# A change to a kernel

A Trainium2 kernel in Tile for eight cores. Each change is traced through the code before it is run; then its result is given, and at the end why.

## The inputs

From the reference program:

~~~python
D_MODEL = 1024
BATCH = 1
SEQ = 256
DEPTH = 1
CHUNK = 64
N_META = 16
POOL_WIDTH = 512
POOL_WINDOWS = (2, 4, 8, 16)
POOL_GROUPS = len(POOL_WINDOWS)
POOL_GROUP_DIM = POOL_WIDTH // POOL_GROUPS
POOL_OUT_DIM = D_MODEL // POOL_GROUPS
CONV_WIDTH = 512
CONV_KERNEL = 31
N_BRANCHES = 2
IN_COLS = POOL_WIDTH + 2 * CONV_WIDTH + N_BRANCHES * D_MODEL
N_EXPERTS = 32
TOP_K = 4
D_EXPERT = D_MODEL
SWIGLU_LIMIT = 7.0
SWIGLU_ALPHA = 1.702
MOE_BLOCK = 256
RMS_EPS = 1e-5
LN_EPS = 1e-5
kernel_name = "hybrid_pool_conformerconv_moe_block"
_drawn_inputs = setup_float32
def setup_float32(seed: int = 0) -> dict:
    key = jax.random.key(0)
    ks = jax.random.split(key, 24)
    f32 = jnp.float32
    n = lambda k, s, sc: jax.random.normal(k, s, f32) * sc
    L_ = DEPTH
    return {
        "x": n(ks[0], (BATCH, SEQ, D_MODEL), 1.0),
        "meta_tokens": n(ks[1], (N_META, D_MODEL), 1.0),
        "norm_mix_g": 1.0 + n(ks[2], (L_, D_MODEL), 0.05),
        "w_in": n(ks[3], (L_, D_MODEL, IN_COLS), D_MODEL ** -0.5),
        "b_in": n(ks[4], (L_, IN_COLS), 0.02),
        "w_pool_grp": n(ks[5], (L_, POOL_GROUPS, POOL_GROUP_DIM, POOL_OUT_DIM), POOL_GROUP_DIM ** -0.5),
        "pool_scale": 1.0 + n(ks[6], (L_, D_MODEL), 0.1),
        "w_dwconv": n(ks[7], (L_, CONV_KERNEL, CONV_WIDTH), CONV_KERNEL ** -0.5),
        "b_dwconv": n(ks[8], (L_, CONV_WIDTH), 0.02),
        "conv_ln_g": 1.0 + n(ks[9], (L_, CONV_WIDTH), 0.05),
        "conv_ln_b": n(ks[10], (L_, CONV_WIDTH), 0.02),
        "w_pw2": n(ks[11], (L_, CONV_WIDTH, D_MODEL), CONV_WIDTH ** -0.5),
        "b_pw2": n(ks[12], (L_, D_MODEL), 0.02),
        "w_out": n(ks[13], (L_, D_MODEL, D_MODEL), D_MODEL ** -0.5),
        "norm_ffn_g": 1.0 + n(ks[14], (L_, D_MODEL), 0.05),
        "router_w": n(ks[15], (L_, D_MODEL, N_EXPERTS), D_MODEL ** -0.5),
        "router_b": n(ks[16], (L_, N_EXPERTS), 0.01),
        "w_gate_up": n(ks[17], (L_, N_EXPERTS, D_MODEL, 2 * D_EXPERT), D_MODEL ** -0.5),
        "b_gate_up": n(ks[18], (L_, N_EXPERTS, 2 * D_EXPERT), 0.02),
        "w_down": n(ks[19], (L_, N_EXPERTS, D_EXPERT, D_MODEL), D_EXPERT ** -0.5),
        "b_down": n(ks[20], (L_, N_EXPERTS, D_MODEL), 0.02),
        "norm_final_g": 1.0 + n(ks[21], (D_MODEL,), 0.05),
    }
def setup_float32(seed=0):
    import zlib
    import numpy as np
    out = dict(_drawn_inputs(seed))
    spreads = {}
    factors = {'b_gate_up': 5.768, 'b_down': 6.568}
    for name, (base, spread) in spreads.items():
        noise = np.random.default_rng([zlib.crc32(name.encode()), seed]).standard_normal(out[name].shape)
        drawn = base * np.exp(spread * noise) if base else spread * noise
        out[name] = __import__('jax').numpy.asarray(drawn.astype(out[name].dtype))
    for name, factor in factors.items():
        out[name] = (out[name] * factor).astype(out[name].dtype)
    return out
def setup_inputs():
    return {k: jnp.asarray(v).astype(jnp.bfloat16) for k, v in setup_float32(0).items()}
~~~

## The kernel

This version passes the check below.

~~~python
import concourse.bass as bass
from concourse import mybir
BF = mybir.dt.bfloat16
F32 = mybir.dt.float32
HF = mybir.dt.float16
ALU = mybir.AluOpType
ACT = mybir.ActivationFunctionType
AX = mybir.AxisListType
C8 = ("core_a", "core_b", "hbm")
RG = [list(range(8))]
D = 1024
NM = 16
L = 272
NE = 4
CAP = 64
EPS = 1e-5
def input_shard_spec():
    return {
        "w_pool_grp": (None, ("core_a", "core_b"), None, "hbm"),
        "pool_scale": (None, C8),
        "w_dwconv": (None, None, C8),
        "b_dwconv": (None, C8),
        "w_pw2": (None, None, C8),
        "b_pw2": (None, C8),
        "w_out": (None, C8, None),
        "w_gate_up": (None, C8, None, None),
        "b_gate_up": (None, C8, None),
        "w_down": (None, C8, None, None),
        "b_down": (None, C8, None),
    }
def kernel(tc, ins, outs):
    nc = tc.nc
    out = outs[0]
    pid = nc.partition_id()
    def sync_dep(later, earlier, why):
        tc.add_manual_dep(
            later.ins, earlier.ins.name,
            mybir.DependencyInfo(mybir.DependencyClass.Sync, mybir.DependencyReason.DATA),
            reason=why)
    def after(later, earlier):
        tc.add_manual_dep(
            later.ins, earlier.ins.name,
            mybir.DependencyInfo(mybir.DependencyClass.NoSync, mybir.DependencyReason.DATA),
            reason="issue order")
    import contextlib
    with contextlib.ExitStack() as st:
        cst = st.enter_context(tc.tile_pool(name="cst", bufs=1))
        wp = st.enter_context(tc.tile_pool(name="wp", bufs=2))
        wpc = st.enter_context(tc.tile_pool(name="wpc", bufs=1))
        est = contextlib.ExitStack()
        sb = est.enter_context(tc.tile_pool(name="sb", bufs=1))
        c_all = cst.tile([128, 8, 128], HF, name="c_all")
        recv1 = cst.tile([128, 2048], HF, name="recv1")
        hn_all = cst.tile([128, 8, 256], HF, name="hn_all")
        g_all = cst.tile([128, 2, 32], F32, name="g_all")
        recv2 = cst.tile([128, 2048], HF, name="recv2")
        o_all = cst.tile([128, 8, 256], BF, name="o_all")
        ones = cst.tile([128, 128], BF, name="ones")
        nc.vector.memset(ones[:], 1.0)
        ident = cst.tile([128, 128], BF, name="ident")
        nc.gpsimd.affine_select(ident[:], ones[:], pattern=[[-1, 128]], base=0, channel_multiplier=1,
                                compare_op=ALU.is_equal, fill=0.0)
        identh = cst.tile([128, 128], HF, name="identh")
        nc.vector.tensor_copy(identh[:], ident[:])
        tri = cst.tile([128, 128], BF, name="tri")
        nc.gpsimd.affine_select(tri[:], ones[:], pattern=[[1, 128]], base=0, channel_multiplier=-1,
                                compare_op=ALU.is_gt, fill=0.0)
        iota1 = cst.tile([128, CAP], F32, name="iota1")
        nc.gpsimd.iota(iota1[:], pattern=[[1, CAP]], base=1, channel_multiplier=0,
                       allow_small_or_imprecise_dtypes=True)
        nhalf = cst.tile([128, 4], F32, name="nhalf")
        nc.vector.memset(nhalf[:], -0.5)
        eps1 = cst.tile([128, 1], F32, name="eps1")
        nc.vector.memset(eps1[:], EPS)
        warm = cst.tile([128, 4], F32, name="warm")
        nc.scalar.activation(warm[:], nhalf[:], ACT.Sigmoid)
        xt = [sb.tile([128, D], BF, name=f"x{i}") for i in range(2)]
        xm = sb.tile([NM, D], BF, name="xm")
        w_in = sb.tile([128, 8, 512], BF, name="w_in")
        wi = ins["w_in"][0].rearrange("(k p) n -> p k n", p=128)
        rows = sb.tile([64, 128], BF, name="rows")
        b5 = sb.tile([1, 512], BF, name="b5")
        grp = pid // 2
        nc.sync.dma_start(out=xt[0][:], in_=ins["x"][0, 0:128, :])
        nc.sync.dma_start(out=xt[1][:], in_=ins["x"][0, 128:256, :])
        nc.sync.dma_start(out=xm[:], in_=ins["meta_tokens"][:, :])
        nc.sync.dma_start(out=w_in[:, :, 128:192], in_=wi[:, :, bass.ds(512 + pid * 64, 64)])
        nc.sync.dma_start(out=w_in[:, :, 192:256], in_=wi[:, :, bass.ds(1024 + pid * 64, 64)])
        nc.sync.dma_start(out=w_in[:, :, 0:128], in_=wi[:, :, bass.ds(grp * 128, 128)])
        nc.sync.dma_start(out=w_in[:, :, 256:384], in_=wi[:, :, bass.ds(1536 + pid * 128, 128)])
        nc.sync.dma_start(out=w_in[:, :, 384:512], in_=wi[:, :, bass.ds(2560 + pid * 128, 128)])
        nc.vector.memset(rows[:], 0.0)
        nc.scalar.dma_start(out=rows[0:8, :], in_=ins["norm_mix_g"][0].rearrange("(r c) -> r c", c=128))
        nc.scalar.dma_start(out=rows[32:47, :], in_=ins["w_dwconv"][0, 0:30, :].rearrange("(r two) c -> r (two c)", two=2))
        nc.scalar.dma_start(out=rows[47:48, 0:64], in_=ins["w_dwconv"][0, 30:31, :])
        bi = ins["b_in"]
        nc.scalar.dma_start(out=b5[:, 128:256].rearrange("o (a c) -> o a c", a=2),
                            in_=bi[:, 512:1536].rearrange("o (a c) -> o a c", a=2)[:, :, bass.ds(pid * 64, 64)])
        nc.scalar.dma_start(out=b5[:, 0:128], in_=bi[:, bass.ds(grp * 128, 128)])
        nc.scalar.dma_start(out=b5[:, 256:512].rearrange("o (a c) -> o a c", a=2),
                            in_=bi[:, 1536:3584].rearrange("o (a c) -> o a c", a=2)[:, :, bass.ds(pid * 128, 128)])
        nc.gpsimd.dma_start(out=rows[16:17, :], in_=ins["pool_scale"][:, :])
        nc.gpsimd.dma_start(out=rows[17:18, :], in_=ins["b_pw2"][:, :])
        nc.gpsimd.dma_start(out=rows[8:16, :], in_=ins["norm_ffn_g"][0].rearrange("(r c) -> r c", c=128))
        bdw = sb.tile([1, 64], BF, name="bdw")
        nc.gpsimd.dma_start(out=bdw[:], in_=ins["b_dwconv"][:, :])
        w_pool = sb.tile([128, 128], BF, name="w_pool")
        nc.gpsimd.dma_start(out=w_pool[:], in_=ins["w_pool_grp"][0, 0])
        wgu = ins["w_gate_up"]
        wdn = ins["w_down"]
        gu_t, dn_t = [], []
        prev = []
        def load_gu(e, pool):
            g_l = []
            for k in range(8):
                t_ = pool.tile([128, 2048], BF, name=f"gu{k}", tag=f"gu{k}")
                g_l.append(t_)
                i_ = nc.sync.dma_start(out=t_[:], in_=wgu[0, e, k * 128:(k + 1) * 128, :])
                if len(prev) >= 3:
                    sync_dep(i_, prev[-3], "pace")
                prev.append(i_)
            gu_t.append(g_l)
        def load_dn(e, pool):
            d_l = []
            for k in range(4):
                t_ = pool.tile([128, 2048], BF, name=f"dn{k}", tag=f"dn{k}")
                if e < NE - 1:
                    src = wdn[0, e, k * 256:(k + 1) * 256, :].rearrange("(a p) n -> p a n", p=128)
                    t_ = t_[:].rearrange("p (a n) -> p a n", a=2)
                else:
                    src = wdn[0, e, :, k * 256:(k + 1) * 256].rearrange("(a p) n -> p a n", p=128)
                    t_ = t_[:].rearrange("p (a n) -> p a n", a=8)
                d_l.append(t_)
                for a in (slice(0, 4), slice(4, 8)) if (e, k) == (NE - 1, 3) else (slice(None),):
                    i_ = nc.sync.dma_start(out=t_[:, a], in_=src[:, a])
                    sync_dep(i_, prev[-3], "pace")
                    prev.append(i_)
            dn_t.append(d_l)
        for e in range(2):
            load_gu(e, wp)
            load_dn(e, wp)
        load_gu(2, wpc)
        sel = cst.tile([128, 2, 32], HF, name="sel")
        nc.vector.memset(sel[:], 0.0)
        for t in range(2):
            with nc.allow_low_precision("0/1 sums"):
                nc.vector.tensor_reduce(out=sel[:, t, t * 16:(t + 1) * 16],
                                        in_=ident[:].rearrange("p (r j) -> p j r", r=8), axis=AX.X, op=ALU.add)
        identf = cst.tile([128, 128], F32, name="identf")
        nc.vector.tensor_copy(identf[:], ident[:])
        m4 = cst.tile([128, 128], F32, name="m4")
        id32 = cst.tile([128, 32], F32, name="id32")
        nc.vector.tensor_reduce(out=id32[:], in_=ident[:].rearrange("p (q j) -> p j q", q=4), axis=AX.X, op=ALU.add)
        for q in range(4):
            nc.vector.tensor_copy(m4[:, q * 32:(q + 1) * 32], id32[:])
        ident2 = cst.tile([128, 64], BF, name="ident2")
        nc.vector.tensor_tensor(ident2[:], ident[:, 0:64], ident[:, 64:128], op=ALU.add)
        ptab = cst.tile([128, 8, 4], F32, name="ptab")
        nc.vector.memset(ptab[:], 0.0)
        for g, w in enumerate((2, 4, 8, 16)):
            nc.vector.memset(ptab[:, 2 * g:2 * g + 2, g:g + 1], 1.0 / w)
        pcoef = cst.tile([128, 4], F32, name="pcoef")
        nc.vector.tensor_copy(pcoef[:], ptab[:, bass.ds(pid, 1), :].rearrange("p a g -> p (a g)"))
        with tc.collective(replica_groups=RG, shared_outs=[c_all[:], recv1[:], hn_all[:], g_all[:], recv2[:], o_all[:]],
                           sems=7) as cc:
            s_c, s_r1, s_hn, s_g, s_f, s_f3, s_o = cc.sems
            with tc.psum_pool(name="psA", bufs=8) as pp:
                def bank(dt=F32):
                    n = 512 if dt == F32 else 1024
                    return pp.tile([128, n], dt, name="bank", tag="bank")
                pr_ps = bank(BF)
                nc.tensor.transpose(pr_ps[:, 0:64], rows[:], ident[0:64, 0:64])
                cols = cst.tile([128, 64], F32, name="cols")
                nc.vector.tensor_copy(cols[:], pr_ps[:, 0:64])
                g_mix = lambda k: cols[:, k:k + 1]
                g_ffn = lambda k: cols[:, 8 + k:9 + k]
                onel = sb.tile([1, L], BF, name="onel")
                nc.vector.memset(onel[:], 1.0)
                ss = sb.tile([128, 3], F32, name="ss")
                nc.vector.memset(ss[:], 1.0)
                junk = sb.tile([128, D], BF, name="junk", tag="tA0")
                junk2 = sb.tile([128, D], BF, name="junk2", tag="tA1")
                nc.scalar.activation(junk[:], xt[0][:], ACT.Square, accum_out=ss[:, 0:1])
                nc.vector.scalar_tensor_tensor(out=junk2[:], in0=xt[1][:], scalar=1.0, in1=xt[1][:], op0=ALU.mult,
                                               op1=ALU.mult, accum_out=ss[:, 1:2])
                junk3 = sb.tile([NM, D], BF, name="junk3", tag="tC")
                nc.scalar.activation(junk3[:], xm[:], ACT.Square, accum_out=ss[0:NM, 2:3])
                rs = sb.tile([128, 3], F32, name="rs")
                nc.vector.tensor_scalar(rs[:], ss[:], 1.0 / D, EPS, op0=ALU.mult, op1=ALU.add)
                pow_i = nc.gpsimd.tensor_tensor(rs[:], rs[:], nhalf[:, 0:3], op=ALU.pow)
                wdiag = sb.tile([128, 16, 64], BF, name="wdiag")
                wd_i = nc.gpsimd.tensor_tensor(
                    wdiag[:], ident2[:].unsqueeze(1).to_broadcast([128, 16, 64]),
                    cols[:, 32:48].unsqueeze(2).to_broadcast([128, 16, 64]), op=ALU.mult)
                after(wd_i, pow_i)
                def pool_dma(**kw):
                    after(nc.gpsimd.dma_start(**kw), wd_i)
                w_pw2 = sb.tile([128, 4, 128], BF, name="w_pw2")
                pool_dma(out=w_pw2[:], in_=ins["w_pw2"][0].rearrange("(p k) n -> p k n", k=4))
                lnp = sb.tile([128, 8], BF, name="lnp")
                pool_dma(out=lnp[:, 0:4], in_=ins["conv_ln_g"][0].rearrange("(p k) -> p k", k=4))
                pool_dma(out=lnp[:, 4:8], in_=ins["conv_ln_b"][0].rearrange("(p k) -> p k", k=4))
                lnf = sb.tile([128, 8], F32, name="lnf")
                nc.gpsimd.tensor_copy(lnf[:], lnp[:])
                w_out = sb.tile([128, D], BF, name="w_out")
                pool_dma(out=w_out[:], in_=ins["w_out"][0])
                xown = sb.tile([32, D], BF, name="xown")
                xv = ins["x"][0].rearrange("(t q) d -> t q d", t=2)
                pool_dma(out=xown[:], in_=xv[:, bass.ds(pid * 16, 16), :])
                rw = sb.tile([128, 8, 32], BF, name="rw")
                pool_dma(out=rw[:], in_=ins["router_w"][0].rearrange("(p k) n -> p k n", k=8))
                gfr = sb.tile([128, 8], BF, name="gfr")
                pool_dma(out=gfr[:], in_=ins["norm_ffn_g"][0].rearrange("(p k) -> p k", k=8))
                rb = sb.tile([1, 32], BF, name="rb")
                pool_dma(out=rb[:], in_=ins["router_b"][:, :])
                bgu = cst.tile([9, NE, 2, 128], BF, name="bgu")
                for gi in range(2):
                    nc.vector.memset(bgu[:, :, gi, :], float(gi))
                pool_dma(out=bgu[0:8], in_=ins["b_gate_up"][0].rearrange("e (g m p) -> m e g p", g=2, p=128))
                bdn = cst.tile([NE, D], BF, name="bdn")
                pool_dma(out=bdn[:], in_=ins["b_down"][0])
                gfin = sb.tile([4, 256], BF, name="gfin")
                pool_dma(out=gfin[:], in_=ins["norm_final_g"].rearrange("(q f) -> q f", q=4))
                e8 = cst.tile([9, 8, 64], BF, name="e8")
                nc.vector.memset(e8[:], 1.0)
                nc_e8 = nc.gpsimd.affine_select(e8[0:8], e8[0:8], pattern=[[-1, 8], [0, 64]], base=0,
                                                channel_multiplier=1, compare_op=ALU.is_equal, fill=0.0)
                q4 = cst.tile([4, 4, 32], BF, name="q4")
                nc_q4 = nc.gpsimd.affine_select(q4[:], ones[0:4, :].rearrange("a (b c) -> a b c", b=4), pattern=[[-1, 4], [0, 32]], base=0,
                                        channel_multiplier=1, compare_op=ALU.is_equal, fill=0.0)
                after(nc_e8, wd_i)
                after(nc_q4, wd_i)
                xs = [sb.tile([128, D], HF, name=f"xs{i}", tag=f"tA{i}") for i in range(2)]
                xsm = sb.tile([NM, D], HF, name="xsm", tag="tC")
                nc.vector.tensor_scalar(xs[0][:], xt[0][:], rs[:, 0:1], None, op0=ALU.mult)
                nc.vector.tensor_scalar(xsm[:], xm[:], rs[0:NM, 2:3], None, op0=ALU.mult)
                nc.vector.tensor_scalar(xs[1][:], xt[1][:], rs[:, 1:2], None, op0=ALU.mult)
                xT = sb.tile([128, 8, L], HF, name="xT", tag="tD")
                for k in range(8):
                    tp = bank(HF)
                    ks = slice(k * 128, (k + 1) * 128)
                    nc.tensor.transpose(tp[:, 0:NM], xsm[:, ks], identh[0:NM, 0:NM])
                    nc.tensor.transpose(tp[:, NM:NM + 128], xs[0][:, ks], identh[:])
                    nc.tensor.transpose(tp[:, NM + 128:L], xs[1][:, ks], identh[:])
                    if k % 2:
                        nc.scalar.activation(xT[:, k, :], tp[:, 0:L], ACT.Copy, scale=g_mix(k))
                    else:
                        nc.vector.tensor_scalar(xT[:, k, :], tp[:, 0:L], g_mix(k), None, op0=ALU.mult)
                def proj(c0, t0):
                    ps = bank()
                    nc.tensor.matmul(ps[:, 0:L - t0], b5[:, c0:c0 + 128], onel[:, t0:L], start=True, stop=False)
                    for k in range(8):
                        nc.tensor.matmul(ps[:, 0:L - t0], w_in[:, k, c0:c0 + 128], xT[:, k, t0:L],
                                         start=False, stop=k == 7)
                    return ps
                ps_vg = proj(128, 0)
                a2 = sb.tile([128, 288], HF, name="a2")
                nc.vector.memset(a2[:], 0.0)
                sg = sb.tile([128, L], F32, name="sg", tag="sg")
                nc.scalar.activation(sg[0:64, :], ps_vg[64:128, 0:L], ACT.Sigmoid)
                nc.vector.tensor_tensor(a2[0:64, 14:14 + L], ps_vg[0:64, 0:L], sg[0:64, :], op=ALU.mult)
                nc.scalar.copy(a2[64:128, 13:13 + L], a2[0:64, 14:14 + L])
                ps_u = proj(0, 0)
                c_ps = bank()
                for t in range(2):
                    o_ = c_ps[:, t * 64:(t + 1) * 64]
                    nc.tensor.matmul(o_, ones[0:1, :], bdw[:], start=True, stop=False)
                    for pr in range(16):
                        k0 = 2 * pr + t * 128
                        nc.tensor.matmul(o_, a2[:, k0:k0 + 128], wdiag[:, pr, :], start=False, stop=pr == 15)
                c_sb = sb.tile([128, 128], HF, name="c_sb")
                nc.vector.tensor_copy(c_sb[:], c_ps[:, 0:128])
                inc = cc.remote_dma_broadcast_einops(c_all[:], c_sb[:], remote_sem=s_c, repeat="R p f -> S p R f")
                cc.wait_inc(s_c, inc, acquire=[c_all[:]])
                rw32 = sb.tile([128, 8, 32], F32, name="rw32")
                nc.gpsimd.tensor_copy(rw32[:], rw[:])
                ps_ga = proj(256, NM)
                ps_gb = proj(384, NM)
                sga = sb.tile([128, 256], F32, name="sga")
                sgb = sb.tile([128, 256], F32, name="sgb")
                nc.scalar.activation(sga[:], ps_ga[:, 0:256], ACT.Sigmoid)
                nc.scalar.activation(sgb[:], ps_gb[:, 0:256], ACT.Sigmoid)
                u = sb.tile([128, L], F32, name="u", tag="u")
                nc.vector.tensor_copy(u[:], ps_u[:, 0:L])
                win = [u]
                for i, w in enumerate((1, 2, 4, 8)):
                    s_ = sb.tile([128, L], F32, name=f"win{i}", tag="win", bufs=3)
                    lo = 2 * w - 1
                    nc.vector.tensor_tensor(s_[:, lo:L], win[-1][:, lo:L], win[-1][:, lo - w:L - w], op=ALU.add)
                    win.append(s_)
                dacc = u
                for g in range(4):
                    n_ = sb.tile([128, 256], HF if g == 3 else F32, name=f"dacc{g}", tag="dacc", bufs=2)
                    nc.vector.scalar_tensor_tensor(out=n_[:], in0=win[g + 1][:, NM:L], scalar=pcoef[:, g:g + 1],
                                                   in1=u[:, NM:L] if g == 0 else dacc[:], op0=ALU.mult,
                                                   op1=ALU.subtract if g == 0 else ALU.add)
                    dacc = n_
                ya_ps = bank()
                nc.tensor.matmul(ya_ps[:, 0:256], w_pool[:], dacc[:], start=True, stop=True)
                m1 = sb.tile([128, 256], F32, name="m1")
                nc.vector.scalar_tensor_tensor(out=m1[:], in0=ya_ps[:, 0:256], scalar=cols[:, 16:17], in1=sga[:],
                                               op0=ALU.mult, op1=ALU.mult)
                st6 = sb.tile([128, 2, 6], F32, name="st6")
                mv = sb.tile([128, 2, 2], F32, name="mv")
                cn = sb.tile([128, 2, 512], HF, name="cn", tag="tA0")
                lrs = sb.tile([128, 2], F32, name="lrs")
                cview = c_all[:].rearrange("p r (t c) -> p t r c", t=2)
                ccop = sb.tile([128, 2, 512], HF, name="ccop", tag="tA1")
                for t in range(2):
                    nc.vector.tensor_copy(ccop[:, t, :].rearrange("p (r c) -> p r c", r=8), cview[:, t])
                    nc.vector.bn_stats(st6[:, t, :], ccop[:, t, :])
                    nc.vector.bn_aggr(mv[:, t, :], st6[:, t, :])
                nc.vector.tensor_scalar(lrs[:], mv[:, :, 1], EPS, None, op0=ALU.add)
                nc.gpsimd.tensor_tensor(lrs[:], lrs[:], nhalf[:, 0:2], op=ALU.pow)
                for t in range(2):
                    nc.vector.tensor_scalar(cn[:, t, :], ccop[:, t, :], mv[:, t, 0:1], lrs[:, t:t + 1],
                                            op0=ALU.subtract, op1=ALU.mult)
                sl = sb.tile([128, 4, 256], HF, name="sl", tag="tC")
                yb_ps = bank()
                for k in range(4):
                    tp = bank(HF)
                    for t in range(2):
                        nc.tensor.transpose(tp[:, t * 128:(t + 1) * 128], cn[:, t, :].rearrange("p (c k) -> p k c", k=4)[:, k, :], identh[:])
                    nc.scalar.activation(sl[:, k, :], tp[:, 0:256], ACT.Silu, scale=lnf[:, k:k + 1], bias=lnf[:, 4 + k:5 + k])
                    nc.tensor.matmul(yb_ps[:, 0:256], w_pw2[:, k, :], sl[:, k, :], start=k == 0, stop=k == 3)
                m2 = sb.tile([128, 256], F32, name="m2", tag="sg")
                nc.vector.scalar_tensor_tensor(out=m2[:], in0=yb_ps[:, 0:256], scalar=cols[:, 17:18], in1=sgb[:],
                                               op0=ALU.add, op1=ALU.mult)
                mixed = sb.tile([128, 256], HF, name="mixed")
                nc.vector.tensor_tensor(mixed[:], m1[:], m2[:], op=ALU.add)
                part1 = sb.tile([128, 2048], HF, name="part1", tag="tD")
                for t in range(2):
                    for h in range(2):
                        ps = bank()
                        nc.tensor.matmul(ps[:], mixed[:, t * 128:(t + 1) * 128], w_out[:, h * 512:(h + 1) * 512],
                                         start=True, stop=True)
                        o_ = part1[:, t * 1024 + h * 512:t * 1024 + (h + 1) * 512]
                        if h:
                            nc.scalar.copy(o_, ps[:])
                        else:
                            nc.vector.tensor_copy(o_, ps[:])
                inc = cc.remote_dma_broadcast_einops(recv1[:], part1[:], remote_sem=s_r1,
                                                     rearrange="R (S j) f -> S (R j) f")
                cc.wait_inc(s_r1, inc, acquire=[recv1[:]])
                gf_ps = bank()
                nc.tensor.matmul(gf_ps[:, 0:256], q4[:].rearrange("a b c -> a (b c)"), gfin[:], start=True, stop=True)
                gfb = cst.tile([128, 256], F32, name="gfb")
                nc.scalar.copy(gfb[:], gf_ps[:, 0:256])
                rb_ps = bank()
                nc.tensor.matmul(rb_ps[0:32, 0:32], ones[0:1, 0:32], rb[:], start=True, stop=True)
                rbb = sb.tile([32, 32], F32, name="rbb")
                nc.vector.tensor_copy(rbb[:], rb_ps[0:32, 0:32])
                hq_ps = bank()
                hT_ps = bank()
                for q in range(4):
                    nc.tensor.matmul(hq_ps[q * 32:(q + 1) * 32, 0:256], ident[0:32, 0:32], xown[:, q * 256:(q + 1) * 256],
                                     start=True, stop=False, tile_position=(0, q * 32), skip_group_check=True)
                for k in range(8):
                    nc.tensor.matmul(hT_ps[:, k * 32:(k + 1) * 32], xown[:].rearrange("r (c k) -> r k c", k=8)[:, k, :], ident[0:32, 0:32],
                                     start=k == 0, stop=False, skip_group_check=True)
                for t in range(2):
                    for q in range(4):
                        nc.tensor.matmul(hq_ps[q * 32:(q + 1) * 32, 0:256], sel[:, t, :],
                                         recv1[:, t * 1024 + q * 256:t * 1024 + (q + 1) * 256],
                                         start=False, stop=t == 1, tile_position=(0, q * 32), skip_group_check=True)
                for t in range(2):
                    for k in range(8):
                        nc.tensor.matmul(hT_ps[:, k * 32:(k + 1) * 32],
                                         recv1[:, t * 1024:(t + 1) * 1024].rearrange("r (c k) -> r k c", k=8)[:, k, :],
                                         sel[:, t, :],
                                         start=False, stop=t == 1, skip_group_check=True)
                hq = cst.tile([128, 256], F32, name="hq")
                nc.vector.tensor_copy(hq[:], hq_ps[:, 0:256])
                ssq = sb.tile([128, 1], F32, name="ssq")
                hjunk = sb.tile([128, 256], BF, name="hjunk")
                nc.scalar.activation(hjunk[:], hq_ps[:, 0:256], ACT.Square, accum_out=ssq[:])
                hgT = sb.tile([128, 8, 32], F32, name="hgT", tag="u")
                nc.vector.tensor_tensor(hgT[:], hT_ps[:, 0:256].rearrange("p (k t) -> p k t", k=8),
                                        gfr[:].unsqueeze(2).to_broadcast([128, 8, 32]), op=ALU.mult)
                sm_ps = bank()
                nc.tensor.matmul(sm_ps[:, 0:1], m4[:], ssq[:], start=True, stop=True)
                hrs = sb.tile([128, 1], F32, name="hrs")
                nc.vector.tensor_scalar(hrs[:], sm_ps[:, 0:1], 1.0 / D, EPS, op0=ALU.mult, op1=ALU.add)
                nc.gpsimd.tensor_tensor(hrs[:], hrs[:], nhalf[:, 0:1], op=ALU.pow)
                hnq = sb.tile([128, 256], HF, name="hnq")
                nc.vector.tensor_scalar(hnq[:], hq[:], hrs[:], None, op0=ALU.mult)
                inc = cc.remote_dma_broadcast_einops(hn_all[:], hnq[:], remote_sem=s_hn,
                                                     repeat="R (i j) f -> S (R j) i f", sizes={"j": 16})
                cc.wait_inc(s_hn, inc, acquire=[hn_all[:]])
                lg_ps = bank()
                for k in range(8):
                    nc.tensor.matmul(lg_ps[0:32, 0:32], hgT[:, k, :], rw32[:, k, :], start=k == 0, stop=k == 7)
                lg = sb.tile([32, 32], F32, name="lg")
                nc.vector.scalar_tensor_tensor(out=lg[:], in0=lg_ps[0:32, 0:32], scalar=hrs[0:32, :], in1=rbb[:],
                                               op0=ALU.mult, op1=ALU.add)
                m8 = sb.tile([32, 8], F32, name="m8")
                nc.vector.max(out=m8[:], in_=lg[:])
                nm = sb.tile([32, 1], F32, name="nm")
                nc.vector.tensor_scalar(nm[:], m8[:, 0:1], -1.0, None, op0=ALU.mult)
                ex = sb.tile([32, 32], F32, name="ex")
                nc.scalar.activation(ex[:], lg[:], ACT.Exp, bias=nm[:])
                exm = sb.tile([32, 32], F32, name="exm")
                es = sb.tile([32, 1], F32, name="es")
                nc.vector.scalar_tensor_tensor(out=exm[:], in0=lg[:], scalar=m8[:, 3:4], in1=ex[:], op0=ALU.is_ge,
                                               op1=ALU.mult, accum_out=es[:])
                nc.vector.reciprocal(es[:], es[:])
                gt = sb.tile([32, 32], F32, name="gt")
                nc.vector.tensor_scalar(gt[:], exm[:], es[:], None, op0=ALU.mult)
                inc = cc.remote_dma_broadcast_einops(g_all[:], gt[:], remote_sem=s_g,
                                                     repeat="R (t j) e -> S (R j) t e", sizes={"j": 16})
                cc.wait_inc(s_g, inc, acquire=[g_all[:]])
            est.close()
            wp3 = st.enter_context(tc.tile_pool(name="wp3", bufs=1, reuse_waits="tile"))
            lt = st.enter_context(tc.tile_pool(name="lt", bufs=1, reuse_waits="tile"))
            load_dn(2, wp3)
            load_gu(3, wp)
            load_dn(3, wp)
            with tc.psum_pool(name="acc", bufs=1) as pacc, tc.psum_pool(name="pf", bufs=1) as pf, \
                    tc.psum_pool(name="psB", bufs=3) as pp:
                def bank(dt=F32):
                    n = 512 if dt == F32 else 1024
                    return pp.tile([128, n], dt, name="bankB", tag="bankB")
                g4 = lt.tile([128, 2, 4], F32, name="g4")
                nc.vector.tensor_copy(g4[:], g_all[:, :, bass.ds(pid * 4, 4)])
                g4b = lt.tile([128, 2, 4], BF, name="g4b")
                nc.vector.tensor_copy(g4b[:], g4[:])
                mk = lt.tile([128, 2, 4], BF, name="mk")
                nc.vector.tensor_scalar(mk[:], g4[:], 0.0, None, op0=ALU.is_gt)
                rk_ps = bank()
                nc.tensor.matmul(rk_ps[:, 0:4], tri[:], mk[:, 0, :], start=True, stop=True)
                nc.tensor.matmul(rk_ps[:, 4:8], tri[:], mk[:, 1, :], start=True, stop=False)
                nc.tensor.matmul(rk_ps[:, 4:8], ones[:], mk[:, 0, :], start=False, stop=True)
                pos = lt.tile([128, 8], F32, name="pos")
                nc.vector.scalar_tensor_tensor(out=pos[:], in0=rk_ps[:, 0:8], scalar=1.0,
                                               in1=mk[:].rearrange("p t e -> p (t e)"), op0=ALU.add, op1=ALU.mult)
                def dispatch(p):
                    pp_ = pos
                    if p:
                        pp_ = lt.tile([128, 8], F32, name="posp")
                        nc.vector.tensor_scalar(pp_[:], pos[:], float(-CAP * p), None, op0=ALU.add)
                    S = lt.tile([128, 8, CAP], HF, name="S")
                    nc.vector.tensor_tensor(S[:], iota1[:].unsqueeze(1).to_broadcast([128, 8, CAP]),
                                            pp_[:].unsqueeze(2).to_broadcast([128, 8, CAP]), op=ALU.is_equal)
                    xg = lt.tile([128, 8, NE * CAP], HF, name="xg")
                    for k in range(8):
                        ps = bank()
                        for t in range(2):
                            q, f = (k // 2), (k % 2) * 128
                            nc.tensor.matmul(ps[:, 0:256], hn_all[:, q * 2 + t, f:f + 128],
                                             S[:, t * 4:(t + 1) * 4, :].rearrange("p e s -> p (e s)"),
                                             start=t == 0, stop=t == 1)
                        if k % 2:
                            nc.scalar.activation(xg[:, k, :], ps[:, 0:256], ACT.Copy, scale=g_ffn(k))
                        else:
                            nc.vector.tensor_scalar(xg[:, k, :], ps[:, 0:256], g_ffn(k), None, op0=ALU.mult)
                    sgT = lt.tile([128, NE, 2, 128], HF, name="sgTp" if p else "sgT")
                    for t in range(2):
                        Sg = lt.tile([128, NE, 2, CAP], HF, name=f"Sg{t}")
                        nc.gpsimd.tensor_tensor(Sg[:, :, 0, :], S[:, t * 4:(t + 1) * 4, :],
                                                g4b[:, t, :].unsqueeze(2).to_broadcast([128, NE, CAP]), op=ALU.mult)
                        nc.gpsimd.tensor_copy(Sg[:, :, 1, :], Sg[:, :, 0, :])
                        ps = bank(HF)
                        for e in range(NE):
                            nc.tensor.transpose(ps[:, e * 128:(e + 1) * 128], Sg[:, e].rearrange("p a s -> p (a s)"),
                                                identh[:])
                        nc.vector.tensor_copy(sgT[:, :, t, :], ps[:, 0:512].rearrange("p (e n) -> p e n", e=NE))
                    return xg, sgT
                xg0, sgT0 = dispatch(0)
                for t in range(2):
                    nc.tensor.matmul(rk_ps[0:1, 8:12], ones[:, 0:1], mk[:, t, :], start=t == 0, stop=t == 1)
                cmax = lt.tile([1, 1], F32, name="cmax")
                nc.vector.tensor_reduce(out=cmax[:], in_=rk_ps[0:1, 8:12], axis=AX.X, op=ALU.max)
                cnt_i = lt.tile([1, 1], mybir.dt.int32, name="cnt_i")
                nc.vector.tensor_copy(cnt_i[:], cmax[:])
                ET = mybir.EngineType
                cnt = nc.values_load(cnt_i[0:1, 0:1], engines=(ET.PE, ET.Activation, ET.DVE, ET.Pool), min_val=0,
                                     max_val=256)
                g4T = lt.tile([4, 2, 128], BF, name="g4T")
                ps = bank(BF)
                for t in range(2):
                    nc.tensor.transpose(ps[0:4, t * 128:(t + 1) * 128], g4b[:, t, :], ident[:])
                nc.vector.tensor_copy(g4T[:].rearrange("p t n -> p (t n)"), ps[0:4, 0:256])
                acc = [[pacc.tile([128, 512], F32, name=f"acc{t}{h}") for h in range(2)] for t in range(2)]
                for t in range(2):
                    for h in range(2):
                        nc.tensor.matmul(acc[t][h][:], g4T[:, t, :], bdn[:].rearrange("e (q h f) -> e q h f", h=2, f=128)[:, :, h, :], start=True, stop=False,
                                         skip_group_check=True)
                def gate_up(e, xg, gw, sfx=""):
                    pg, pu = bank(), bank()
                    for gi, ps in ((0, pg), (1, pu)):
                        nc.tensor.matmul(ps[:], bgu[:, e, gi, :], e8[:].rearrange("a b c -> a (b c)"), start=True,
                                         stop=False, skip_group_check=True)
                    for k in range(8):
                        if k == 4:
                            yield
                        for gi, ps in ((0, pg), (1, pu)):
                            for m in range(8):
                                c0 = gi * 1024 + m * 128
                                nc.tensor.matmul(ps[:, m * CAP:(m + 1) * CAP], gw[k][:, c0:c0 + 128],
                                                 xg[:, k, e * CAP:(e + 1) * CAP],
                                                 start=False, stop=k == 7, skip_group_check=True)
                    ga = lt.tile([128, 512], HF, name="ga", bufs=2)
                    nc.vector.tensor_scalar(ga[:], pg[:], 7.0, None, op0=ALU.min)
                    sg_ = lt.tile([128, 512], HF, name="sgm", bufs=2)
                    sig_i = nc.scalar.activation(sg_[:], ga[:], ACT.Sigmoid, scale=1.702)
                    if e == NE - 1 and not sfx:
                        after(nc.scalar.activation(warm[:], ones[:, 0:4], ACT.Sqrt), sig_i)
                    up = lt.tile([128, 512], HF, name="up", bufs=2)
                    nc.vector.tensor_scalar(up[:], pu[:], 8.0, -6.0, op0=ALU.min, op1=ALU.max)
                    gs = lt.tile([128, 512], HF, name="gs", bufs=2)
                    nc.vector.tensor_tensor(gs[:], up[:], ga[:], op=ALU.mult)
                    av = lt.tile([128, 8, CAP], HF, name="av" + sfx, bufs=1 if sfx else 2)
                    nc.vector.tensor_tensor(av[:].rearrange("p m s -> p (m s)"), gs[:], sg_[:], op=ALU.mult)
                    yield av
                def down(av, dw):
                    py = bank()
                    for k in range(8):
                        for h in range(2):
                            nc.tensor.matmul(py[h * 64:(h + 1) * 64, :], av[:, k, :],
                                             dw[k // 2][:, k % 2, :].rearrange("p (q h f) -> p q h f", h=2,
                                                                                               f=128)[:, :, h, :],
                                             start=k == 0, stop=k == 7, tile_position=(0, h * 64), skip_group_check=True)
                    ysb = lt.tile([128, 512], HF, name="ysb", bufs=2)
                    nc.scalar.copy(ysb[:], py[:])
                    return ysb
                def combine(e, sgT, ysb):
                    for t in range(2):
                        for h in range(2):
                            nc.tensor.matmul(acc[t][h][:], sgT[h * 64:(h + 1) * 64, e, t, :],
                                             ysb[h * 64:(h + 1) * 64, :], start=False, stop=False,
                                             tile_position=(h * 64, 0), skip_group_check=True)
                def down_q(c, av):
                    py = bank()
                    for k in range(8):
                        for h in range(2):
                            nc.tensor.matmul(py[h * 64:(h + 1) * 64, 0:128], av[:, k, :],
                                             dn_t[NE - 1][c][:, k, h * 128:(h + 1) * 128], start=k == 0, stop=k == 7,
                                             tile_position=(0, h * 64), skip_group_check=True)
                    yq = lt.tile([128, 128], HF, name="yq", bufs=2)
                    if c % 2:
                        nc.vector.tensor_copy(yq[:], py[:, 0:128])
                    else:
                        nc.scalar.copy(yq[:], py[:, 0:128])
                    return yq
                def combine_q(c, yq):
                    for t in range(2):
                        for h in range(2):
                            nc.tensor.matmul(acc[t][h][:, c * 128:(c + 1) * 128], sgT0[h * 64:(h + 1) * 64, NE - 1, t, :],
                                             yq[h * 64:(h + 1) * 64, :], start=False, stop=True,
                                             tile_position=(h * 64, 0), skip_group_check=True)
                def overflow(p):
                    with tc.If(cnt > CAP * p):
                        xg, sgT = dispatch(p)
                        for e in range(NE):
                            gw, dw = [], []
                            for k in range(8):
                                gw.append(wpc.tile([128, 2048], BF, name=f"gu{k}", tag=f"gu{k}"))
                                nc.gpsimd.dma_start(out=gw[k][:], in_=wgu[0, e, k * 128:(k + 1) * 128, :])
                            for k in range(4):
                                dw.append(wp3.tile([128, 2048], BF, name=f"dn{k}", tag=f"dn{k}")[:].rearrange(
                                    "p (a n) -> p a n", a=2))
                                nc.gpsimd.dma_start(out=dw[k], in_=wdn[0, e, k * 256:(k + 1) * 256, :].rearrange(
                                    "(a p) n -> p a n", p=128))
                            av = [v for v in gate_up(e, xg, gw, "o")][-1]
                            combine(e, sgT, down(av, dw))
                        if p < 3:
                            overflow(p + 1)
                f_ps = pf.tile([128, 512], F32, name="f_ps")
                part2 = lt.tile([128, 4, 2, 256], HF, name="part2")
                ssf = lt.tile([128, 1], F32, name="ssf")
                fjunk = lt.tile([128, 256], BF, name="fjunk")
                def sum_q(qs):
                    for q in qs:
                        for t in range(2):
                            nc.tensor.matmul(f_ps[q * 32:(q + 1) * 32, 0:256], sel[:, t, :],
                                             recv2[:, q * 512 + t * 256:q * 512 + (t + 1) * 256],
                                             start=False, stop=t == 1, tile_position=(0, q * 32), skip_group_check=True)
                    ps_ = slice(qs[0] * 32, (qs[-1] + 1) * 32)
                    nc.scalar.activation(fjunk[ps_, :], f_ps[ps_, 0:256], ACT.Square, accum_out=ssf[ps_, :])
                with tc.manual_schedule(engines={mybir.EngineType.PE}):
                    nc.tensor.matmul(f_ps[:, 0:256], identf[:], hq[:], start=True, stop=False, skip_group_check=True)
                    g = [gate_up(e, xg0, gu_t[e]) for e in range(NE)]
                    run = lambda e: [v for v in g[e]][-1]
                    av0 = run(0)
                    av1 = run(1)
                    y0 = down(av0, dn_t[0])
                    av2 = run(2)
                    combine(0, sgT0, y0)
                    y1 = down(av1, dn_t[1])
                    next(g[3])
                    combine(1, sgT0, y1)
                    y2 = down(av2, dn_t[2])
                    av3 = next(g[3])
                    combine(2, sgT0, y2)
                    overflow(1)
                    yq = [None] * 4
                    for c in range(3):
                        yq[c] = down_q(c, av3)
                        if c:
                            combine_q(c - 1, yq[c - 1])
                    combine_q(2, yq[2])
                    for t in range(2):
                        for h, cp in ((0, nc.vector.tensor_copy), (1, nc.scalar.copy)):
                            cp(part2[:, 0:3, t, h * 128:(h + 1) * 128], acc[t][h][:, 0:384].rearrange("p (q f) -> p q f", q=3))
                    inc = cc.remote_dma_broadcast_einops(
                        recv2[:, 0:1536], part2[:, 0:3].rearrange("p q t f -> p (q t f)"), remote_sem=s_f,
                        rearrange="R (S j) f -> S (R j) f")
                    yq[3] = down_q(3, av3)
                    combine_q(3, yq[3])
                    for t in range(2):
                        for h, cp in ((0, nc.vector.tensor_copy), (1, nc.scalar.copy)):
                            cp(part2[:, 3, t, h * 128:(h + 1) * 128], acc[t][h][:, 384:512])
                    inc3 = cc.remote_dma_broadcast_einops(
                        recv2[:, 1536:2048], part2[:, 3].rearrange("p t f -> p (t f)"), remote_sem=s_f3,
                        rearrange="R (S j) f -> S (R j) f")
                    cc.wait_inc(s_f, inc, acquire=[recv2[:, 0:1536]])
                    sum_q([0, 1, 2])
                    cc.wait_inc(s_f3, inc3, acquire=[recv2[:, 1536:2048]])
                    sum_q([3])
                    sm2 = bank()
                    nc.tensor.matmul(sm2[:, 0:1], m4[:], ssf[:], start=True, stop=True)
                std = lt.tile([128, 1], F32, name="std")
                nc.scalar.activation(std[:], sm2[:, 0:1], ACT.Sqrt, scale=1.0 / D, bias=eps1[:])
                nc.vector.reciprocal(std[:], std[:])
                oq = lt.tile([128, 256], BF, name="oq")
                nc.vector.scalar_tensor_tensor(out=oq[:], in0=f_ps[:, 0:256], scalar=std[:], in1=gfb[:], op0=ALU.mult,
                                               op1=ALU.mult)
                inc = cc.remote_dma_broadcast_einops(o_all[:], oq[:], remote_sem=s_o,
                                                     repeat="R (i j) f -> S (R j) i f", sizes={"j": 16})
                cc.wait_inc(s_o, inc, acquire=[o_all[:]])
        ov = out[0].rearrange("(t p) (q f) -> p t q f", t=2, q=4)
        oa = o_all[:].rearrange("p (q t) f -> p t q f", t=2)
        nc.sync.dma_start(out=ov[:, 0], in_=oa[:, 0])
        nc.scalar.dma_start(out=ov[:, 1], in_=oa[:, 1])
~~~

## The check

Each version is built for the chip and then run in the instruction-level simulator with its race detector on. The run must end, and the outputs must be finite and agree with the reference within bounds. A version can fail by a data race, a semaphore race, a deadlock, NaN or inf, wrong values, a read of memory that it has not written, or a refusal by the build. The simulator fills memory that was never written with NaN and refuses most reads of bytes that still belong to an earlier tile. Tile gives a tile its slot at its first write; tiles of one tag take their slots in the order in which the code first writes them, while other ready work may be reordered; a deadlock over slots is found when the kernel is built.

## Change 1, to the kernel above

~~~diff
--- before.py
+++ after.py
@@ -433,15 +433,11 @@
                 pos = lt.tile([128, 8], F32, name="pos")
                 nc.vector.scalar_tensor_tensor(out=pos[:], in0=rk_ps[:, 0:8], scalar=1.0,
                                                in1=mk[:].rearrange("p t e -> p (t e)"), op0=ALU.add, op1=ALU.mult)
-                def dispatch(p):
-                    pp_ = pos
-                    if p:
-                        pp_ = lt.tile([128, 8], F32, name="posp")
-                        nc.vector.tensor_scalar(pp_[:], pos[:], float(-CAP * p), None, op0=ALU.add)
+                def dispatch(more):
                     S = lt.tile([128, 8, CAP], HF, name="S")
                     nc.vector.tensor_tensor(S[:], iota1[:].unsqueeze(1).to_broadcast([128, 8, CAP]),
-                                            pp_[:].unsqueeze(2).to_broadcast([128, 8, CAP]), op=ALU.is_equal)
-                    xg = lt.tile([128, 8, NE * CAP], HF, name="xg")
+                                            pos[:].unsqueeze(2).to_broadcast([128, 8, CAP]), op=ALU.is_equal)
+                    xg = lt.tile([128, 8, NE * CAP], HF, name="xg", tag="part2" if more else "xg")
                     for k in range(8):
                         ps = bank()
                         for t in range(2):
@@ -453,7 +449,7 @@
                             nc.scalar.activation(xg[:, k, :], ps[:, 0:256], ACT.Copy, scale=g_ffn(k))
                         else:
                             nc.vector.tensor_scalar(xg[:, k, :], ps[:, 0:256], g_ffn(k), None, op0=ALU.mult)
-                    sgT = lt.tile([128, NE, 2, 128], HF, name="sgTp" if p else "sgT")
+                    sgT = lt.tile([128, NE, 2, 128], HF, name="sgTo" if more else "sgT")
                     for t in range(2):
                         Sg = lt.tile([128, NE, 2, CAP], HF, name=f"Sg{t}")
                         nc.gpsimd.tensor_tensor(Sg[:, :, 0, :], S[:, t * 4:(t + 1) * 4, :],
@@ -465,7 +461,7 @@
                                                 identh[:])
                         nc.vector.tensor_copy(sgT[:, :, t, :], ps[:, 0:512].rearrange("p (e n) -> p e n", e=NE))
                     return xg, sgT
-                xg0, sgT0 = dispatch(0)
+                xg0, sgT0 = dispatch(False)
                 for t in range(2):
                     nc.tensor.matmul(rk_ps[0:1, 8:12], ones[:, 0:1], mk[:, t, :], start=t == 0, stop=t == 1)
                 cmax = lt.tile([1, 1], F32, name="cmax")
@@ -473,8 +469,7 @@
                 cnt_i = lt.tile([1, 1], mybir.dt.int32, name="cnt_i")
                 nc.vector.tensor_copy(cnt_i[:], cmax[:])
                 ET = mybir.EngineType
-                cnt = nc.values_load(cnt_i[0:1, 0:1], engines=(ET.PE, ET.Activation, ET.DVE, ET.Pool), min_val=0,
-                                     max_val=256)
+                cnt = nc.values_load(cnt_i[0:1, 0:1], min_val=0, max_val=256)
                 g4T = lt.tile([4, 2, 128], BF, name="g4T")
                 ps = bank(BF)
                 for t in range(2):
@@ -548,25 +543,22 @@
                             nc.tensor.matmul(acc[t][h][:, c * 128:(c + 1) * 128], sgT0[h * 64:(h + 1) * 64, NE - 1, t, :],
                                              yq[h * 64:(h + 1) * 64, :], start=False, stop=True,
                                              tile_position=(h * 64, 0), skip_group_check=True)
-                def overflow(p):
-                    with tc.If(cnt > CAP * p):
-                        xg, sgT = dispatch(p)
+                fgu = [wp.tile([128, 2048], BF, name=f"gu{k}", tag=f"gu{k}") for k in range(8)]
+                fdn = [wp.tile([128, 2048], BF, name=f"dn{k}", tag=f"dn{k}")[:].rearrange("p (a n) -> p a n", a=2)
+                       for k in range(4)]
+                def overflow():
+                    with tc.If(cnt > CAP), tc.For_i(CAP, cnt, CAP):
+                        nc.vector.tensor_scalar(pos[:], pos[:], -float(CAP), None, op0=ALU.add)
+                        xg, sgT = dispatch(True)
                         for e in range(NE):
-                            gw, dw = [], []
                             for k in range(8):
-                                gw.append(wpc.tile([128, 2048], BF, name=f"gu{k}", tag=f"gu{k}"))
-                                nc.gpsimd.dma_start(out=gw[k][:], in_=wgu[0, e, k * 128:(k + 1) * 128, :])
+                                nc.gpsimd.dma_start(out=fgu[k][:], in_=wgu[0, e, k * 128:(k + 1) * 128, :])
                             for k in range(4):
-                                dw.append(wp3.tile([128, 2048], BF, name=f"dn{k}", tag=f"dn{k}")[:].rearrange(
-                                    "p (a n) -> p a n", a=2))
-                                nc.gpsimd.dma_start(out=dw[k], in_=wdn[0, e, k * 256:(k + 1) * 256, :].rearrange(
+                                nc.gpsimd.dma_start(out=fdn[k], in_=wdn[0, e, k * 256:(k + 1) * 256, :].rearrange(
                                     "(a p) n -> p a n", p=128))
-                            av = [v for v in gate_up(e, xg, gw, "o")][-1]
-                            combine(e, sgT, down(av, dw))
-                        if p < 3:
-                            overflow(p + 1)
+                            av = [v for v in gate_up(e, xg, fgu, "o")][-1]
+                            combine(e, sgT, down(av, fdn))
                 f_ps = pf.tile([128, 512], F32, name="f_ps")
-                part2 = lt.tile([128, 4, 2, 256], HF, name="part2")
                 ssf = lt.tile([128, 1], F32, name="ssf")
                 fjunk = lt.tile([128, 256], BF, name="fjunk")
                 def sum_q(qs):
@@ -587,18 +579,19 @@
                     av2 = run(2)
                     combine(0, sgT0, y0)
                     y1 = down(av1, dn_t[1])
+                    combine(1, sgT0, y1)
+                    overflow()
                     next(g[3])
-                    combine(1, sgT0, y1)
                     y2 = down(av2, dn_t[2])
                     av3 = next(g[3])
                     combine(2, sgT0, y2)
-                    overflow(1)
                     yq = [None] * 4
                     for c in range(3):
                         yq[c] = down_q(c, av3)
                         if c:
                             combine_q(c - 1, yq[c - 1])
                     combine_q(2, yq[2])
+                    part2 = lt.tile([128, 4, 2, 256], HF, name="part2")
                     for t in range(2):
                         for h, cp in ((0, nc.vector.tensor_copy), (1, nc.scalar.copy)):
                             cp(part2[:, 0:3, t, h * 128:(h + 1) * 128], acc[t][h][:, 0:384].rearrange("p (q f) -> p q f", q=3))
~~~

### Trace

1. The hunks in the diff's order.
 - `dispatch(more)` drops `posp`, reads `pos`, and puts `xg` under tag `part2` when `more`.
 - `sgTp` becomes `sgTo`.
 - `dispatch(False)` replaces `dispatch(0)`.
 - `values_load` loses its `engines=` tuple.
 - `fgu`/`fdn` are made from `wp`, tags `gu{k}`/`dn{k}`, in place of `wpc`/`wp3` tiles.
 - The nested `If`s become one `tc.If(cnt > CAP)` around `tc.For_i(CAP, cnt, CAP)`, with an in-place update of `pos`.
 - `overflow()` moves ahead of `next(g[3])`, and `combine(1, ...)` ahead of it.
 - `part2` is declared later, after `combine_q(2, yq[2])`.

2. Trip counts and pass numbers. The old code ran pass p when cnt > 64p, for p = 1..3. The new loop takes i = 64, 128, ... while i < cnt.
 - cnt = 64: the `If` is skipped; the old code skipped too.
 - cnt = 65 or 128: i = 64 only, one trip; the old code ran p = 1 only.
 - cnt = 129: i = 64, 128, two trips.
 - cnt = 256: 64, 128, 192, three trips, as p = 1, 2, 3.
The counts agree at every edge.

3. Does the in-place `pos` hold the right offset? `nc.vector.tensor_scalar(pos[:], pos[:], -float(CAP), None, op0=ALU.add)` runs at the head of each trip: minus 64 on trip 1, minus 128 on trip 2, minus 192 on trip 3. That equals `float(-CAP * p)`. A token not routed has pos 0 and goes to -64 and lower, never in `iota1` = 1..64. A token of rank 70 goes to 6 on trip 1 and -58 on trip 2, so it matches once. After the loop nothing reads `pos`. The only earlier reader is the `S` of `dispatch(False)`, on the same VectorE; it is a tracked write-after-read and it is traced first. All values are exact integers in F32. The output is a full-tile SBUF write of four-byte elements, legal on VectorE.

4. Is `xg0` still alive when the loop dispatches? It is: `g[3]` has not yet started, and it reads `xg[:, k, e * CAP:(e + 1) * CAP]` with `xg0`. In the old order the overflow came after `av3`, so sharing tag `xg` was harmless. Now the loop's tile has tag `part2`, a different slot, so `xg0` is not overwritten and no wait on `g[3]` arises. `sgT0` is read later by `combine(2, ...)` and `combine_q`; the loop writes `sgTo`, so that survives as well. `S`, `Sg0` and `Sg1` share slots with the first dispatch, but their readers there (the xg matmuls, the Pool multiplies and copies, and the transposes) all precede the loop.

5. Tag `part2`, one slot. First writers in code order: the loop's `xg`, then `part2`. The sizes are 8 * 256 * 2 = 4096 bytes and 4 * 2 * 256 * 2 = 4096 bytes. The loop's `xg` was last read by the loop's `gate_up(3, ..., "o")`, before `down_q`. `part2` is first written by the copies out of `acc`, after the loop. Had the declaration stayed above, slots would still go by first write, so the move changes no order. Then `part2[:, 0:3]` and `part2[:, 3]` are both written before the broadcasts that read them. The pool's space does not grow; `posp` even disappears.

6. Weight slots in `wp`, two per tag. For `gu{k}` the first writes run e0 in slot 0, e1 in slot 1, e3 in slot 0 after `run(0)`, then `fgu` in slot 1 after `run(1)`. For `dn{k}`: e0 slot 0, e1 slot 1, e3 slot 0 after `y0 = down(av0, dn_t[0])`, `fdn` slot 1 after `y1 = down(av1, dn_t[1])`. Could `fdn` wait for something behind the overflow? PE order is fixed by `manual_schedule`: run(0), run(1), y0, run(2), combine(0), y1, combine(1), overflow. Every reader of e1's weights stands ahead of the loop, so no cycle forms. Could the overflow overwrite e3's weights, needed afterwards? They sit in slot 0 while `fgu`/`fdn` take slot 1. e2's weights are in `wpc`/`wp3`, which the overflow no longer touches, and `y2 = down(av2, dn_t[2])` after it still finds them. For `fdn` this is the reason the pool changed.

7. Reuse of `fgu` across experts within a trip: eight DMAs into `fgu`, matmuls, then for e = 1 DMAs into the same tiles. Tile tracks the write-after-read on one tile, and the read-after-write through the DMA's completion. From trip to trip the back edge is a drain and an all-engine barrier. The shapes match: `fdn[k]` is [128, 2, 1024] against `"(a p) n -> p a n"` of 256 rows, and `down` indexes `dw[k // 2][:, k % 2, :]`.

8. PSUM. `bankB` has three banks. Is a bank held across the loop? With `next(g[3])` behind `overflow()`, neither pg nor pu of expert 3 is open during it. In the loop, pg and pu take two and py the third; the dispatch banks come and go singly. After the loop, g[3] holds two and `y2` takes the third, as before. The `acc` matmuls in the loop use `start=False`, so they add to sums opened by the `bdn` matmuls; the final `combine_q` follows. Sums commute up to rounding.

9. Smaller buffers. `ysb` (2): y0 and y1 are combined before the loop, four writes in the loop, y2 afterwards. `av` (2): av2 is live across the loop; av3 takes the slot of av1, read by `y1` already. `avo` is separate. The `warm` Sqrt is guarded by `not sfx` and stays with the main expert 3, now after the overflow.

10. Engines and registers. For_i's back edge is a barrier of all engines, so each needs the bound. The old list left out SP; the default names no subset, and an all-engine bound fits the loop. SP's register load needs `cnt_i`, which depends on `mk` alone and not on the e3 loads. Those loads wait for PE work ahead of the overflow, so SP reaches the `If` whichever comes first. The e3 DMAs may be in flight at loop entry; their semaphores are Tile's to handle, and the printed lines do not show that handling. No collective wait sits in the loop.

11. Weighing. No fault is found. The riskiest new access is the write of `fgu`/`fdn` in `wp`, closed by `y1 = down(av1, dn_t[1])` standing before `overflow()`; next is the loop's `xg`, closed by `tag="part2" if more else "xg"`. The residue is a runtime loop nested in an `If` under `manual_schedule`, where a build-side objection is possible but unsupported by any line. With 256 tokens spread over 32 experts by four, the mean is 32 per expert, so the loop is likely not even entered. The forecast is a pass.

Verdict before the run: it passes the check (chance of passing: 80 in 100).

### Result

The version passed the check.

## Why change 1 passed

A near version deadlocked:

~~~text
concourse.bass_interp.DeadlockException: Deadlock detected!
Tile xg_1264 (needed by I-1248, BassTileConditionalBlock from kernel.py::550) is waiting for a slot of tag 'xg' (without tag= or offset=, a tile's tag is its name) of pool 'lt' (bufs=1); all of that tag's slots are held by xg_672.
If the tiles on a line above must be live at the same time, raise bufs= for their tag or give some of them another tag.
Core 0, ins I-2026, InstMatmult from kernel.py::486 deadlocked waiting for instruction I-1248, BassTileConditionalBlock from kernel.py::550 to start in instruction I-2026
[cut]
~~~

From that version to this one:

~~~diff
--- before.py
+++ after.py
@@ -438,5 +438,5 @@
                     nc.vector.tensor_tensor(S[:], iota1[:].unsqueeze(1).to_broadcast([128, 8, CAP]),
                                             pos[:].unsqueeze(2).to_broadcast([128, 8, CAP]), op=ALU.is_equal)
-                    xg = lt.tile([128, 8, NE * CAP], HF, name="xg")
+                    xg = lt.tile([128, 8, NE * CAP], HF, name="xg", tag="part2" if more else "xg")
                     for k in range(8):
                         ps = bank()
@@ -560,5 +560,4 @@
                             combine(e, sgT, down(av, fdn))
                 f_ps = pf.tile([128, 512], F32, name="f_ps")
-                part2 = lt.tile([128, 4, 2, 256], HF, name="part2")
                 ssf = lt.tile([128, 1], F32, name="ssf")
                 fjunk = lt.tile([128, 256], BF, name="fjunk")
@@ -593,4 +592,5 @@
                             combine_q(c - 1, yq[c - 1])
                     combine_q(2, yq[2])
+                    part2 = lt.tile([128, 4, 2, 256], HF, name="part2")
                     for t in range(2):
                         for h, cp in ((0, nc.vector.tensor_copy), (1, nc.scalar.copy)):
~~~

The easiest place to break was the loop's dispatch tile. `overflow()` now stands before `next(g[3])`, so the first tile `xg0` still has readers after the loop: the expert 3 matmuls that take `xg[:, k, e * CAP:(e + 1) * CAP]`. Tag `xg` in pool `lt` has one slot. A second tile of that tag, first written inside the `If`, could only get the slot after those matmuls, and in PE's fixed order they come after the block.

The near version did exactly this. Its message says `xg_1264`, needed by the conditional block, waits for a slot of tag `xg` (bufs=1) held by `xg_672`, while the matmul I-2026 waits for that block to start. That the matmul belongs to the postponed expert 3 is likely; the message does not name the expert.

The line that prevents it is `tag="part2" if more else "xg"`. The slot of `part2` is free at the loop, because `part2` is first written only after `combine_q(2, yq[2])`, when the loop's readers are done. Both tiles take 4096 bytes per partition. In the old kernel the same sharing was safe because `overflow(1)` followed `av3`, the last use of `xg0`. The rule, one slot per buffer of a tag, comes from the message and the stated slot rules.

On a chip. No chip run of this version is shown, and a pass in the simulator leaves that open.

The trace in hindsight. Step 4 decided it: it saw that `xg0` is read after the loop and that the new tag avoids a wait on `g[3]`. Step 5 closed the sharing with `part2`.

Step 5's "The pool's space does not grow" holds on a recount: the loop's `xg` adds nothing, `posp` goes, and `sgTo` replaces `sgTp`. Step 9's "four writes in the loop" is per trip, which is right.

Step 10 rested on unprinted lines: the default engine set of `values_load` and the handling of semaphores of DMAs in flight at loop entry. The pass settles that the build accepts a `For_i` inside an `If` under `manual_schedule`; whether any core entered the loop is not shown.

To carry over. When a conditional block is moved ahead of work that stood before it, check each single-slot tag of which the block first writes a new tile: an earlier tile of that tag still read after the block in a fixed engine order closes a cycle.
